# A change to a kernel

A Trainium2 kernel in raw Bass. Each change is traced through the code before it is run; then its result is given, and at the end why.

## The inputs

From the reference program:

~~~python
D_MODEL = 1024
BATCH = 1
SEQ = 512
DEPTH = 1
ATTN_HEADS = 8
ATTN_KV_HEADS = 2
ATTN_HEAD_DIM = 64
Q_PER_KV = ATTN_HEADS // ATTN_KV_HEADS
WINDOW = 128
ATTN_BLOCK = WINDOW
ATTN_WIDTH = ATTN_HEADS * ATTN_HEAD_DIM
KV_WIDTH = ATTN_KV_HEADS * ATTN_HEAD_DIM
HGRN_HEADS = 4
HGRN_KEY_DIM = 128
HGRN_VAL_DIM = 128
HGRN_WIDTH = HGRN_HEADS * HGRN_VAL_DIM
HGRN_KEY_WIDTH = HGRN_HEADS * HGRN_KEY_DIM
HGRN_CHUNK = 32
MIX_WIDTH = ATTN_WIDTH + HGRN_WIDTH
IN_SPLITS = [ATTN_WIDTH, KV_WIDTH, KV_WIDTH, HGRN_KEY_WIDTH, HGRN_KEY_WIDTH, HGRN_WIDTH, HGRN_WIDTH]
IN_WIDTH = sum(IN_SPLITS)
N_GROUPS = 4
EXPERTS_PER_GROUP = 8
N_EXPERTS = N_GROUPS * EXPERTS_PER_GROUP
TOP_K = 2
EXPERT_FF = D_MODEL // 4
NORM_EPS = 1e-6
NEG_INF = -1e30
CTX_LEN = 256
GRID_W = 64
SGU_WIDTH = 1024
SGU_GROUPS = 8
SGU_GROUP_DIM = SGU_WIDTH // SGU_GROUPS
CHUNK = 128
TINY_DIM = 64
ATTN_BLOCK_2 = 128
ROPE_BASE = 10000.0
NA_HEADS = 16
NA_HEAD_DIM = 32
NA_WIDTH = NA_HEADS * NA_HEAD_DIM
def setup_inputs(seed=0):
    out = dict(first_inputs(seed))
    for name, value in second_inputs(seed + 1).items():
        if name != "x":
            out[name + "_2"] = value
    return out
def setup_inputs(seed=0):
    import zlib
    import numpy as np
    out = dict(_drawn_inputs(seed))
    spreads = {}
    factors = {'ln1_pre': 2.955,
     'ln1_post': 3.207,
     'ln2_post': 13.303,
     'attn_out_norm': 3.31,
     'hgrn_lb': 8.0,
     'hgrn_out_norm': 3.701,
     'b_router_group': 8.0,
     'b_router_expert': 3.698,
     'b_in_2': 15.474,
     'sgu_ln_b_2': 82.647,
     'na_rpb_2': 29.793,
     'attn_sinks': 8.0,
     'ctx_2': 25.84,
     'b_ada_2': 3.023,
     'sgu_ln_g_2': 9.554,
     'sgu_b_s_2': 9.303,
     'c_ctx_2': 6.795,
     'tiny_w_o_2': 3.37,
     'b_router_2': 3.001}
    for name, (base, spread) in spreads.items():
        noise = np.random.default_rng([zlib.crc32(name.encode()), seed]).standard_normal(out[name].shape)
        drawn = base * np.exp(spread * noise) if base else spread * noise
        out[name] = __import__('jax').numpy.asarray(drawn.astype(out[name].dtype))
    for name, factor in factors.items():
        out[name] = (out[name] * factor).astype(out[name].dtype)
    return out
~~~

## The kernel

This version passes the check below. Parts that the changes do not touch are left out, as marked.

~~~python
import concourse.bass as bass
from concourse import mybir
from contextlib import ExitStack
F32 = mybir.dt.float32
F32R = mybir.dt.float32r
BF16 = mybir.dt.bfloat16
I32 = mybir.dt.int32
U32 = mybir.dt.uint32
ALU = mybir.AluOpType
ACT = mybir.ActivationFunctionType
AXX = mybir.AxisListType.X
EPS = 1e-6
# ... lines 13 to 37 left out
    def up(self, who, *key, by=1):
        self.count[who] = self.count.get(who, 0) + by
        if self.book.counting:
            assert key not in self.at, (self.name, key)
            self.at[key] = (who, self.count[who])
        assert self.at[key] == (who, self.count[who])
        return self.book.sem(f"{self.name}_{who}"), by
    def to(self, *key):
        if self.book.counting:
            return None, 0
        who, value = self.at[key]
        return self.book.sem(f"{self.name}_{who}"), value
# ... lines 50 to 52 left out
    def wait_ge(self, sem, value):
        if sem is not None and self.seen.get(id(sem), 0) < value:
            self.eng.wait_ge(sem, value)
            self.seen[id(sem)] = value
class Slot:
    def __init__(self, ring, at, ap, free, name):
        self.ring, self.at, self.ap, self.free, self.name = ring, at, ap, free, name
    def up(self):
        return self.ring.stage.up(f"slot{self.ring.lane.get(self.at, self.at)}", *self.name, by=16)
# ... lines 62 to 70 left out
        self.order = list(range(len(self.bufs)))
    def turn(self, stage, key, out, order=None):
        order = self.order if order is None else order
        at = order.pop(0)
        order.append(at)
        free = [st.to(*key) for st, key in self.until[at]]
        self.until[at] = [(stage, out)]
        self.table[(stage.name, key)] = at
        return Slot(self, at, self.bufs[at], free, (stage.name,) + key)
    def of(self, stage, *key):
        at = self.table.get((stage.name, key), 0) if self.book.counting else self.table[(stage.name, key)]
        return Slot(self, at, self.bufs[at], None, (stage.name,) + key)
def cut(ap, k):
    return ap.rearrange("p (a b) -> p a b", a=k)
def bc(ap, shape):
    return ap.broadcast_to(shape)
def build(nc, a, out):
    ctx = ExitStack()
    with ctx:
# ... lines 90 to 94 left out
        banks = Ring(book, "bank", psum)
# ... lines 96 to 108 left out
        X = mem(4096)
# ... lines 110 to 114 left out
        SCR = mem(4096)
# ... lines 116 to 120 left out
        ident = mem(128)
# ... lines 122 to 156 left out
        nmix, nffn, bada2, binc = vec2[:, 16:24], vec2[:, 24:32], vec2[:, 32:80], vec2[:, 80:126]
# ... lines 158 to 174 left out
        HP2 = [[v[:, k, :] for k in range(8)] for v in (H2HI, H2LO)]
        W2S = halves("b", 2 * 2048)
# ... lines 177 to 189 left out
        def pe_mm(pe, pairs, o, start=True, stop=True, check=False):
            for i, (l, r) in enumerate(pairs):
                z = pe.matmul(o, l, r, start=start and i == 0, stop=stop and i == len(pairs) - 1, skip_group_check=check)
            return z
        def dve_rstd(dve, w, st, tag, ss, r, width):
            dve.tensor_scalar(r, ss, 1.0 / width, EPS, ALU.mult, ALU.add).then_inc(*st.up("dve", tag, "ms"))
            w.wait_ge(*st.to(tag, "root"))
            dve.reciprocal(r, r).then_inc(*st.up("dve", tag, "rstd"))
        def act_root(act, w, st, tag, r):
            w.wait_ge(*st.to(tag, "ms"))
            act.activation(r, r, ACT.Sqrt).then_inc(*st.up("act", tag, "root"))
        def act_squares(act, w, st, tag, views, junk, ss, need):
            for i, v in enumerate(views):
                w.wait_ge(*need(i))
                if i:
                    w.wait_ge(*st.to(tag, "sq", i - 1))
                act.activation(junk, v, ACT.Square, accum_out=ss[:, i:i + 1]).then_inc(*st.up("act", tag, "sq", i))
        def pe_turn(pe, w, st, tag, k, srcs, out, nt=4, order=None):
# ... lines 208 to 213 left out
        def sp_weight(sp, w, st, i, src, n, out, order=None):
# ... lines 215 to 218 left out
        def act_hi(act, w, st, i, q, W, n, need=()):
            s = ring.of(st, "w", i)
            w.wait_ge(*s.landed)
            for key in need:
                w.wait_ge(*key)
            if i:
                w.wait_ge(*st.to("mm", i - 1, q))
            act.activation(W[q][0][:, 0:n // 2], s.ap[:, q * (n // 2):(q + 1) * (n // 2)], ACT.Copy).then_inc(
                *st.up("act", "hi", i, q))
        def dve_lo(dve, w, st, i, q, W, n):
            s = ring.of(st, "w", i)
            w.wait_ge(*s.landed)
            w.wait_ge(*st.to("hi", i, q))
            hi, lo = (v[:, 0:n // 2] for v in W[q])
            dve.tensor_tensor(lo, s.ap[:, q * (n // 2):(q + 1) * (n // 2)], hi.bitcast(F32), ALU.subtract).then_inc(
                *st.up("dve", "lo", i, q))
# ... lines 235 to 237 left out
        def pe_feat(pe, w, st, i, q, js, W, H, n=2048, order=None):
            wh, wl = (cut(v[:, 0:n // 2], 4) for v in W[q])
            w.wait_ge(*st.to("lo", i, q))
            for j in js:
                b = banks.turn(st, ("f", i, j), ("out", i, j), order) if q == 0 else banks.of(st, "f", i, j)
                if q == 0:
                    for f in b.free:
                        w.wait_ge(*f)
                c = slice(j * 128, (j + 1) * 128)
                pairs = []
                for k in range(4):
                    pairs += three((wh[:, k, c], wl[:, k, c]), (H[0][4 * q + k], H[1][4 * q + k]))
                z = pe_mm(pe, pairs, b.ap, q == 0, q == 1, True)
            return z
        def pe_tokm(pe, w, st, i, q, c0, c1, W, H, bias=None, n=2048, order=None, between=None, need=None):
# ... lines 253 to 291 left out
        ADA = [(a["ada1"], MOD1, bada1, 1), (a["ada2"], MOD2, bada2, 2)]
# ... lines 293 to 305 left out
        def sp_ada(sp, w, n, order=None):
# ... lines 307 to 312 left out
        def pe_ada(pe, w, n, order=None):
# ... lines 314 to 336 left out
        def pe_ada_fold(pe, w, n, order=None):
# ... lines 338 to 344 left out
        def dve_ada(dve, w, n):
            layer, sec, half = PAIRS[n]
            _, MOD, bias, width = ADA[layer]
# ... lines 348 to 355 left out
        def dve_spread(dve, w, st, tag, layer, sec, G, need=()):
            dve_diag(dve, w, st, tag, layer, sec, G, need)
            dve_spread_rows(dve, w, st, tag, G)
        def dve_diag(dve, w, st, tag, layer, sec, G, need=()):
# ... lines 360 to 372 left out
        def pe_spread(pe, w, st, tag, G, order=None):
# ... lines 374 to 411 left out
        def act_norm_split(act, w, st, G, S, H, ks):
            w.wait_ge(*st.to("G", ks[0] // 4))
            for k in ks:
                if k % 2 == 0:
# ... lines 416 to 418 left out
                    act.activation(split_full(k), banks.of(st, "n", "T", k).ap, ACT.Identity, bias=S[:, k:k + 1],
                                   scale=G[:, k:k + 1]).then_inc(*st.up("act", "full", k))
# ... lines 421 to 461 left out
        lbm, e0, e1, lb, oml = (small[:, 16 + 4 * i:20 + 4 * i] for i in range(5))
# ... lines 463 to 495 left out
        PP = [cut(slots[3], 8), cut(slots[4], 8)]
# ... lines 497 to 838 left out
        def pe_turn1(pe, w, n):
            P = PP[n % 2]
# ... lines 841 to 1032 left out
        def pe_tile_turn(pe, w, st, t, xn, nt=4):
# ... lines 1034 to 1052 left out
        def pe_tile_major(pe, w, st, t, halves=range(2)):
# ... lines 1054 to 1085 left out
        def act_wo_squares(act, w, t):
            for half in range(2):
                w.wait_ge(*wo.to("r", t, half))
                act.activation(scr3[:, t, half * 512:half * 512 + 512], banks.of(wo, "r", t, half).ap, ACT.Square,
                               accum_out=sqs(t)[:, half:half + 1]).then_inc(*wo.up("act", "sq", t, half))
# ... lines 1091 to 1097 left out
        def act_tile_cols(act, w, st, t, G, S, dst):
# ... lines 1099 to 1102 left out
            for k in range(4):
                act.activation(dst(k, t), b[:, k * 128:(k + 1) * 128], ACT.Identity, bias=S[:, k:k + 1],
                               scale=G[:, k:k + 1]).then_inc(*st.up("act", *(("h", t, 0) if k == 3 else ("h0", t, k))))
# ... lines 1106 to 1115 left out
        def act_tile_major(act, w, st, t, H, halves=range(2)):
# ... lines 1117 to 1319 left out
        PBT = [tensor_at(f"pb{i}", 1024, BF16, at + 512 * i) for i in range(NP4)]
# ... lines 1321 to 1439 left out
        def dve_mask(dve, w, x, q):
            st, P = x.st, PBT[q % NP4]
# ... lines 1442 to 1475 left out
        def dve_rows(dve, w, x, q):
            st, v, s1 = x.st, number_view(banks.of(x.st, "nr", q)), S1T[q % 2]
# ... lines 1478 to 1544 left out
        def pe_gate(pe, w, x, e):
            st = x.st
            s0, s1 = ring.of(st, "gu", e, 0), ring.of(st, "gu", e, 1)
            w0, w1_ = cut(s0.ap, 4), cut(s1.ap, 4)
            X = XB[e % 2]
# ... lines 1550 to 2065 left out
        nx, nc_, l2 = stage("nx"), stage("nc"), stage("l2")
# ... lines 2067 to 2070 left out
        UT = cut(take(4096), 8)
# ... lines 2072 to 2076 left out
        TT = cut(take(768), 4)
        TTC = cut(take(128), 2)
        TQ, TK, TKC = take(512), take(512), take(256)
        CXT = cut(ACC[:, 0:2048], 2)
        VN = acc3
        BIN_AT = at
        BIN = take(1728)
        GB = cut(SCR[:, 0:2048], 2)
        WSQ = cut(SCR[:, 2048:3072], 8)
# ... lines 2086 to 2089 left out
        PBUF = [take(768) for _ in range(3)]
        PTB = [cut(take(768), 6) for _ in range(2)]
        PTB2 = [cut(take(768), 6) for _ in range(2)]
        JUNK = take(1024)
        TO = take(256)
# ... lines 2095 to 2098 left out
        L2 = ("late", 4)
# ... lines 2100 to 2153 left out
        def act_l2(act, w):
            w.wait_ge(*fa.st.to("over"))
            act.dma_start(BIN[0:1, 0:1216], a["bin_row"][:, 0:1216]).then_inc(*l2.up("bin", "bin", 0, by=16))
            act.dma_start(BIN[0:1, 1216:1728], a["bin_row"][:, 1216:1728]).then_inc(*l2.up("bin", "bin", 1, by=16))
            for t in range(4):
                w.wait_ge(*ca.to("sum", t))
                act.activation(scr3[:, t, :], sum1(t), ACT.Square, accum_out=small[:, t:t + 1]).then_inc(*ca.up("act", "sq", t))
# ... lines 2161 to 2165 left out
                act.activation(scr3[:, t, :], x3[:, t, :], ACT.Square, accum_out=small[:, 12 + t:13 + t]).then_inc(
# ... lines 2167 to 2170 left out
                w.wait_ge(*nx.to(("n", t), "rstd"))
                act.activation(scr3[:, t, :], x3[:, t, :], ACT.Copy, scale=small[:, 40 + t:41 + t]).then_inc(*nx.up("act", "xn", t))
                if t == 1:
                    w.wait_ge(*w2.to("ctx0", 4))
                    act.activation(TKC[0:64, :], banks.of(w2, "ck", 4).ap[0:64, 0:256], ACT.Identity,
                                   bias=binc[0:64, 45:46]).then_inc(*w2.up("act", "ckout", 4))
# ... lines 2177 to 2184 left out
            for i, (dst, src) in enumerate(late):
                act.dma_start(dst, src).then_inc(*l2.up("late", "late", i, by=16))
            act.activation(cut(TWO[64:72, :], 8), bc(ident[64:72, 64:72].unsqueeze(2), [8, 8, 128]), ACT.Copy).then_inc(
                *l2.up("act", "eight"))
            w.wait_ge(*ca.to("y", 3))
            for i in (11, 12):
                for j in range(2):
                    c = (2 * (i - 9) + j) % 4
                    w.wait_ge(*w2.to(*(("ctx", i) if j else ("ctx0", i))))
                    act.activation(NKC[:, c, :], banks.of(w2, "ck", i, j).ap[:, 0:256], ACT.Identity,
                                   bias=binc[:, 8 + 2 * (i - 9) + j:9 + 2 * (i - 9) + j]).then_inc(*w2.up("act", "ckout", i, j))
        def act_hi_part(act, w, t, half):
# ... lines 2197 to 2200 left out
            act.activation(H2HI[:, ks, t * 128:(t + 1) * 128], cut(XT[t % 2], 8)[:, ks, :], ACT.Copy).then_inc(
# ... lines 2202 to 2215 left out
        def dve_l2(dve, w):
# ... lines 2217 to 2219 left out
            for t in range(4):
                rr = small[:, 8 + t:9 + t]
                w.wait_ge(*ca.to("sq", t))
                dve_rstd(dve, w, ca, ("a", t), small[:, t:t + 1], rr, 1024)
                w.wait_ge(*ca.to(("a", t), "rstd"))
# ... lines 2225 to 2239 left out
                elif t == 2:
                    w.wait_ge(*w2.to("ctx", 4))
                    dve.tensor_copy(TTC, cut(banks.of(w2, "cv", 4).ap[:, 0:128], 2)).then_inc(*w2.up("dve", "cvout", 4))
# ... lines 2243 to 2246 left out
        def dve_sum1(dve, w, t):
            s = ring.of(ca, "rows", t)
            w.wait_ge(*s.landed)
            dve.tensor_tensor(sum1(t), s.ap[:, 0:1024], s.ap[:, 1024:2048], ALU.add).then_inc(*ca.up("dve", "sum", t))
        def dve_split(dve, w, t):
# ... lines 2252 to 2255 left out
            dve.tensor_tensor(H2LO[:, :, ts_], cut(XT[t % 2], 8), H2HI[:, :, ts_].bitcast(F32), ALU.subtract).then_inc(
                *nx.up("dve", "hlo", t))
        w2 = stage("w2")
# ... lines 2259 to 2263 left out
        def width2(i):
            return 1536 if i == 4 else 2048
# ... lines 2266 to 2278 left out
        def act_hi2(act, w, i):
            for q in range(2):
                act_hi(act, w, w2, i, q, W2S, width2(i))
        def dve_lo2(dve, w, i):
            for q in range(2):
                dve_lo(dve, w, w2, i, q, W2S, width2(i))
        def pe_w2_feat(pe, w, i):
            for q in range(2):
                pe_feat(pe, w, w2, i, q, (0, 1), W2S, HP2).then_inc(*w2.up("pe", "mm", i, q))
        def pe_w2_tokm(pe, w, i, m, bias, need=None, order=None):
            for q in range(2):
                pe_tokm(pe, w, w2, i, q, 0, m, W2S, HP2, bias, width2(i), order, need=need).then_inc(*w2.up("pe", "mm", i, q))
# ... lines 2291 to 2300 left out
        def pe_ctx_tokm(pe, w, i):
            wv = ctx_weights(w, i)
            b = ctx_bank(w, ("cv", i), ("cvout", i))
            for tt in range(2):
                z = pe_mm(pe, [(HC[:, k, tt * 128:(tt + 1) * 128], wv[:, k, :]) for k in range(8)], b[:, tt * 256:(tt + 1) * 256])
            z.then_inc(*w2.up("pe", "ctx", i))
        def pe_ctx_feat(pe, w, i, js=range(2)):
            wv = ctx_weights(w, i)
            for j in js:
                b = ctx_bank(w, ("ck", i, j), ("ckout", i, j))
                pe_mm(pe, [(wv[:, k, j * 128:(j + 1) * 128], HC[:, k, :]) for k in range(8)], b[:, 0:256]).then_inc(
                    *w2.up("pe", *(("ctx", i) if j else ("ctx0", i))))
        def pe_ctx_tiny(pe, w):
            wv = ctx_weights(w, 4)
            b = ctx_bank(w, ("ck", 4), ("ckout", 4))
            pe_mm(pe, [(wv[:, k, 64:128], HC[:, k, :]) for k in range(8)], b[0:64, 0:256]).then_inc(*w2.up("pe", "ctx0", 4))
            b = ctx_bank(w, ("cv", 4), ("cvout", 4))
            w.wait_ge(*l2.to("bin", 1))
            for tt in range(2):
                z = pe_mm(pe, [(HC[:, k, tt * 128:(tt + 1) * 128], wv[:, k, 128:192]) for k in range(8)]
# ... lines 2321 to 2327 left out
        def act_v(act, w):
            for i in range(5):
                act_hi2(act, w, i + 1)
                if i < 4:
                    w.wait_ge(*w2.to("mm", i, 1))
                    for tp in range(2):
                        act.activation(VN[:, 2 * tp:2 * tp + 2, i * 256:(i + 1) * 256], cut(banks.of(w2, "t", i, tp).ap, 2),
                                       ACT.Gelu).then_inc(*w2.up("act", "tout", i, tp))
        def dve_v(dve, w):
            for i in range(5):
                dve_lo2(dve, w, i + 1)
            w.wait_ge(*w2.to("mm", 4, 1))
            for tp in range(2):
                dve.tensor_copy(TT[:, 2 * tp:2 * tp + 2, :], cut(banks.of(w2, "t", 4, tp).ap[:, 0:384], 2)).then_inc(
                    *w2.up("dve", "tout", 4, tp))
            dve_rope(dve, w)
        ro = stage("ro")
        RO = [PBUF[0][:, 0:256], PBUF[0][:, 256:512]]
        def dve_rope(dve, w):
            cs = rope[:, 0:128].rearrange("p (t a i) -> p t a i", t=4, a=2)
            sn = rope[:, 128:256].rearrange("p (t a i) -> p t a i", t=4, a=2)
            p1 = PBUF[1][:, 0:128].rearrange("p (t a i) -> p t a i", t=4, a=2)
            p2 = PBUF[1][:, 128:256].rearrange("p (t a i) -> p t a i", t=4, a=2)
            w.wait_ge(*w2.to("tout", 4, 1))
            w.wait_ge(*ld.to(*ROWS))
            for q in range(2):
                xv = TT[:, :, 64 * q:64 * q + 64].rearrange("p t (a s i) -> p t a s i", a=2, s=2)
# ... lines 2355 to 2357 left out
                    w.wait_ge(*ro.to("turned", 0, 1))
                dve.tensor_tensor(p1, x1, cs, ALU.mult).then_inc(*ro.up("dve", "x1c", q))
                dve.tensor_tensor(p2, x2, sn, ALU.mult).then_inc(*ro.up("dve", "x2s", q))
                w.wait_ge(*ro.to("x2s", q))
                dve.tensor_tensor(o1, p1, p2, ALU.subtract).then_inc(*ro.up("dve", "turned", q, 0))
                w.wait_ge(*ro.to("turned", q, 0))
                dve.tensor_tensor(p1, x2, cs, ALU.mult).then_inc(*ro.up("dve", "x2c", q))
                dve.tensor_tensor(p2, x1, sn, ALU.mult).then_inc(*ro.up("dve", "x1s", q))
                w.wait_ge(*ro.to("x1s", q))
# ... lines 2367 to 2539 stand in the diff
                b = banks.turn(sg, ("mm", g), ("oa", g))
                for f in b.free:
                    w.wait_ge(*f)
                w.wait_ge(*lnst.to("vn", 3))
                w.wait_ge(*ta.to("wst", 1))
                cols = slice(g * 128, (g + 1) * 128)
                w.wait_ge(*l2.to("eight"))
                w.wait_ge(*ta.to("totT"))
                pe.matmul(b.ap, TWO[0:72, cols], TQ[0:72, :], start=True, stop=False, skip_group_check=True)
                for n in range(4):
                    z = pe.matmul(b.ap[:, n * 128:(n + 1) * 128], VN[:, n, cols], WST[:, cols], start=False, stop=n == 3,
                                  skip_group_check=True)
                z.then_inc(*sg.up("pe", "mm", g))
        def dve_sg(dve, w):
            w.wait_ge(*w2.to("out", 8, 1))
            for g in range(8):
                w.wait_ge(*sg.to("mm", g))
                dve.tensor_tensor(UT[:, g, :], UT[:, g, :], banks.of(sg, "mm", g).ap, ALU.mult).then_inc(*sg.up("dve", "oa", g))
        def pe_qkv(pe, w):
            for i in range(9, 13):
                pe_w2_feat(pe, w, i)
# ... lines 2561 to 2566 left out
            for i in (13, 14):
                pe_w2_feat(pe, w, i)
# ... lines 2569 to 2573 left out
        def act_queries(act, c, b, col):
            b = by_rows(b)
            act.activation(NQ[:, c, 0:256].rearrange("p (g k x) -> p k g x", g=2, k=8),
                           b[:, :, 0:48].rearrange("p k (g z) -> p k g z", g=2)[:, :, :, 0:16], ACT.Identity, bias=col)
            act.activation(by_rows(NQ[:, c, 256:384]), b[:, :, 48:64], ACT.Identity, bias=col)
            return act.activation(NQ[:, c, 384:512].rearrange("p (s k x) -> p k s x", s=2, k=8),
                                  b[:, :, 0:48].rearrange("p k (g z) -> p k g z", g=2)[:, :, :, 16:24], ACT.Identity, bias=col)
        def act_qkv(act, w):
            w.wait_ge(*sg.to("mm", 7))
            for i in range(9, 15):
                act_hi2(act, w, i + 1)
                w.wait_ge(*w2.to("mm", i, 1))
                if i >= 13:
                    for j in range(2):
                        c, b = 2 * (i - 13) + j, by_rows(banks.of(w2, "f", i, j).ap)
                        act.activation(VT[:, c, 0:512].rearrange("p (s k x) -> p k s x", s=2, k=8),
                                       b.rearrange("p k (s x) -> p k s x", s=2), ACT.Copy)
                        act.activation(by_rows(VT[:, c, 512:768]), b[:, :, 16:48], ACT.Copy).then_inc(*w2.up("act", "out", i, j))
                    continue
                for j in range(2):
                    c = (2 * (i - 9) + j) % 4
                    col = binc[:, 8 + 2 * (i - 9) + j:9 + 2 * (i - 9) + j]
                    b = banks.of(w2, "f", i, j).ap
                    (act_queries(act, c, b, col) if i < 11 else act.activation(NK[:, c, :], b, ACT.Identity, bias=col)).then_inc(
                        *w2.up("act", "out", i, j))
        def dve_qkv(dve, w):
            w.wait_ge(*sg.to("mm", 7))
# ... lines 2601 to 2637 left out
        def pool_na(pool, w):
            nb = a["nabias"].rearrange("h q n -> q h n")
            for n in range(NG):
                c, m = n // 4, n % 4
                if n >= 2:
                    w.wait_ge(*na.to("e1", n - 2, 3))
                else:
                    w.wait_ge(*sg.to("mm", 7))
                at_ = 0
# ... lines 2647 to 2687 left out
        def pe_values(pe, w, n):
# ... lines 2689 to 2695 left out
            w.wait_ge(*w2.to("cvout", 14))
# ... lines 2697 to 2721 left out
        def pe_na(pe, w):
            NS_[:], NT_[:], NO_[:], NG_[:] = [0, 1, 2, 3], [4, 5], [6], [7]
            w.wait_ge(*w2.to("ckout", 12, 1))
            w.wait_ge(*w2.to("cvout", 14))
            w.wait_ge(*w2.to("out", 12, 1))
            for n in range(NG + 1):
# ... lines 2728 to 2737 left out
                else:
                    for q in range(2):
                        pe_feat(pe, w, w2, 19, q, (0, 1), W2S, HP2, order=NS_).then_inc(*w2.up("pe", "mm", 19, q))
# ... lines 2741 to 2749 left out
        def pe_part(pe, w, n):
            b_, j, step = part(n)
            i, js = 15 + b_, slice(j * 128, (j + 1) * 128)
            if step < 2:
# ... lines 2754 to 2763 left out
                pe_mm(pe, pairs, b.ap, q == 0, q == 1, True).then_inc(*w2.up("pe", "mm" if j else "mm0", i, q))
# ... lines 2765 to 2806 left out
        def act_exponent(act, w, n, r):
            P, st = P8[4 * (n % 2) + r], stN[n % 2]
# ... lines 2809 to 2850 left out
        def dve_scaled(dve, w, n, r):
            P, st = P8[4 * (n % 2) + r], stN[n % 2]
# ... lines 2853 to 2963 left out
        ws = take(4)
# ... lines 2965 to 2975 left out
        def dve_v2(dve, w):
# ... lines 2977 to 3009 left out
            dve.tensor_reduce(ws, mk, AXX, ALU.add).then_inc(*n3.up("dve", "total"))
            w.wait_ge(*n3.to("total"))
            dve.reciprocal(ws, ws).then_inc(*n3.up("dve", "inv"))
            w.wait_ge(*n3.to("inv"))
            dve.tensor_scalar(ws, ws, 2.5, None, ALU.mult).then_inc(*n3.up("dve", "ws"))
            w.wait_ge(*n3.to("ws"))
            dve.tensor_tensor(w2v, mk, bc(ws.unsqueeze(2), [128, 4, 64]), ALU.mult).then_inc(*n3.up("dve", "w"))
# ... lines 3017 to 3029 left out
        def pe_sh(pe, w):
# ... lines 3031 to 3033 left out
            for j in range(2):
                for q in range(2):
# ... lines 3036 to 3042 left out
                    pe_mm(pe, [(wv[:, k, j * 128:(j + 1) * 128], ht3[:, k, :]) for k in range(8)], b.ap).then_inc(
# ... lines 3044 to 3095 left out
        def act_xb(act, w):
# ... lines 3097 to 3100 left out
            for t in range(4):
                w.wait_ge(*cb.to("x", t))
                if t:
                    w.wait_ge(*cb.to("sq", t - 1))
                act.activation(XBALL[:, 0:1024], x3[:, t, :], ACT.Square, accum_out=ssx[:, t:t + 1]).then_inc(
                    *cb.up("act", "sq", t))
                if t:
                    act_root(act, w, cb, ("f", t - 1), rx[:, t - 1:t])
            act_root(act, w, cb, ("f", 3), rx[:, 3:4])
        def dve_xb(dve, w):
            dve_experts(dve, w, xb, fb)
            dve_further(dve, w, xb, fb)
            for t in range(4):
# ... lines 3114 to 3119 left out
                for half in range(2):
                    oh = o[:, half * 512:half * 512 + 512]
                    dve.tensor_tensor(oh, oh, banks.of(cb, "sum", t, half).ap, ALU.add).then_inc(*cb.up("dve", "joined", t, half))
# ... lines 3123 to 3130 left out
        def dve_finish(dve, w, t):
            w.wait_ge(*cb.to("sq", t))
            dve_rstd(dve, w, cb, ("f", t), ssx[:, t:t + 1], rx[:, t:t + 1], 1024)
            w.wait_ge(*cb.to(("f", t), "rstd"))
# ... lines 3135 to 3139 left out
            w.wait_ge(*n3.to("hrows", 3))
            pool_experts(pool, w, xb, fb)
            pool_further(pool, w, xb, fb)
        def pe_program(pe):
            w = Waits(pe)
            pe_start(pe, w)
            pe_win1(pe, w)
            pe_wo(pe, w)
            pe_xa(pe, w)
# ... lines 3149 to 3155 stand in the diff
            pe_gates(pe, w)
            pe_v2(pe, w)
            pe_sh(pe, w)
            pe_xb(pe, w)
        def act_program(act):
            w = Waits(act)
            act_start(act, w)
            act_win1(act, w)
            act_wo(act, w)
            act_router1(act, w)
            act_xa(act, w)
# ... lines 3167 to 3173 stand in the diff
            act_v2(act, w)
            act_sh(act, w)
            act_xb(act, w)
        def dve_program(dve):
            w = Waits(dve)
            dve_start(dve, w)
            dve_win1(dve, w)
            dve_wo(dve, w)
            dve_n2(dve, w)
            dve_xa(dve, w)
# ... lines 3184 to 3190 stand in the diff
            dve_gates(dve, w)
            dve_v2(dve, w)
            dve_sh(dve, w)
            dve_xb(dve, w)
        def pool_program(pool):
            w = Waits(pool)
            pool_first(pool, w)
            pool_rows1(pool, w)
            pool_xa(pool, w)
# ... lines 3200 to 3218 left out
        for st in book.stages:
# ... lines 3220 to 3238 left out
def _lay(i):
# ... lines 3240 to 3258 left out
    binc = np.concatenate([cols(bin2[0:1024]), cols(bin2[2240:3264]), cols(bin2[3776:5824]),
# ... lines 3260 to 3276 left out
    inv = (f(10000.0) ** (-np.arange(16, dtype=f) / f(16))).astype(f)
# ... lines 3278 to 3349 left out
~~~

## The check

Each version is built for the chip and then run in the instruction-level simulator with its race detector on. The run must end, and the outputs must be finite and agree with the reference within bounds. A version can fail by a data race, a semaphore race, a deadlock, NaN or inf, wrong values, a read of memory that it has not written, or a refusal by the build. The simulator fills memory that was never written with NaN and refuses most reads of bytes that still belong to an earlier tile.

## Change 1, to the kernel above

~~~diff
--- before.py
+++ after.py
@@ -2367,173 +2367,238 @@
                 dve.tensor_tensor(o2, p1, p2, ALU.add).then_inc(*ro.up("dve", "turned", q, 1))
         lnst = stage("ln")
         s1, mu, s2, r2 = (small[:, 4 * i:4 * i + 4] for i in range(4))
-        def pe_u(pe, w):
-            for i in range(5, 9):
-                if i == 8:
-                    pe_ta_turned(pe, w)
-                pe_w2_feat(pe, w, i)
-        def act_u(act, w):
-            for i in range(5, 9):
-                act_hi2(act, w, i + 1)
-                w.wait_ge(*w2.to("mm", i, 1))
-                for j in range(2):
-                    c = 2 * (i - 5) + j
-                    act.activation(UT[:, c, :], banks.of(w2, "f", i, j).ap, ACT.Gelu, bias=binc[:, c:c + 1]).then_inc(
-                        *w2.up("act", "out", i, j))
-                if i == 6:
-                    act_squares(act, w, lnst, "n", [VN[:, t, :] for t in range(4)], JUNK, s2, lambda t: lnst.to("centred", t))
-                if i == 7:
-                    act_root(act, w, lnst, "n", r2)
-        def dve_u(dve, w):
-            for i in range(5, 9):
-                if i < 8:
-                    dve_lo2(dve, w, i + 1)
-                if i == 5:
-                    w.wait_ge(*w2.to("tout", 3, 1))
-                    for t in range(4):
-                        dve.tensor_reduce(s1[:, t:t + 1], VN[:, t, :], AXX, ALU.add).then_inc(*lnst.up("dve", "sum", t))
-                    w.wait_ge(*lnst.to("sum", 3))
-                    dve.tensor_scalar(mu, s1, 1.0 / 1024, None, ALU.mult).then_inc(*lnst.up("dve", "mean"))
-                elif i == 6:
-                    w.wait_ge(*lnst.to("mean"))
-                    for t in range(4):
-                        dve.tensor_scalar(VN[:, t, :], VN[:, t, :], mu[:, t:t + 1], None, ALU.subtract).then_inc(
-                            *lnst.up("dve", "centred", t))
-                else:
-                    if i == 7:
-                        w.wait_ge(*lnst.to("n", "sq", 3))
-                        dve_rstd(dve, w, lnst, "n", s2, r2, 1024)
-                        w.wait_ge(*lnst.to("n", "rstd"))
-                        w.wait_ge(*l2.to(*L2))
-                    for t in ((0, 1) if i == 7 else (2, 3)):
-                        dve.scalar_tensor_tensor(VN[:, t, :], VN[:, t, :], r2[:, t:t + 1], GB[:, 0, :], ALU.mult, ALU.mult).then_inc(
-                            *lnst.up("dve", "scaled", t))
-                        w.wait_ge(*lnst.to("scaled", t))
-                        dve.tensor_tensor(VN[:, t, :], VN[:, t, :], GB[:, 1, :], ALU.add).then_inc(*lnst.up("dve", "vn", t))
-                    if i == 8:
-                        dve_ta_turned(dve, w)
-                        dve_lo2(dve, w, 9)
         ta = stage("ta")
         stat = [small[:, 64 + 4 * i:68 + 4 * i] for i in range(3)]
         WST = JUNK
-        TS, TT_, TO_ = [0, 1, 2, 3], [4, 5, 6], [7]
+        UB, TS, TT_ = [0, 1, 2, 3], [4, 5], [6, 7]
+        def pe_u(pe, w):
+            UB[:], TS[:], TT_[:] = [0, 1, 2, 3], [4, 5], [6, 7]
+            for i in range(5, 9):
+                for q in range(2):
+                    for j in range(2):
+                        z = pe_feat(pe, w, w2, i, q, (j,), W2S, HP2, order=UB)
+                        if j:
+                            z.then_inc(*w2.up("pe", "mm", i, q))
+                        pe_ta_piece(pe, w, 4 * (i - 6) + 2 * q + j)
+        def pe_ta_piece(pe, w, at_):
+            if at_ == -2:
+                pe_ta_turned(pe, w)
+            elif at_ in (0, 2, 4, 6):
+                pe_ta_scores(pe, w, at_ // 2)
+                if at_:
+                    pe_ta_turns(pe, w, at_ // 2 - 1)
+            elif at_ == 8:
+                pe_ta_turns(pe, w, 3)
+                pe_ta_ready(pe, w, 0)
+            elif at_ in (3, 5, 7, 9):
+                pe_ta_out(pe, w, (at_ - 3) // 2)
+                if at_ == 9:
+                    pe_ta_ready(pe, w, 1)
+            elif at_ == 10:
+                pe_ta_total(pe, w)
         def pe_ta_turned(pe, w):
             for q in range(2):
-                b = banks.turn(ta, ("q", q), ("tq", q))
+                b = banks.turn(ta, ("q", q), ("tq", q), TS)
                 for f in b.free:
                     w.wait_ge(*f)
                 w.wait_ge(*ro.to("turned", q, 1))
                 for t in range(4):
                     z = pe.transpose(b.ap[0:64, t * 128:(t + 1) * 128], RO[q][:, t * 64:(t + 1) * 64], ident)
                 z.then_inc(*ta.up("pe", "q", q))
-        def dve_ta_turned(dve, w):
-            for q in range(2):
-                w.wait_ge(*ta.to("q", q))
-                dve.tensor_copy((TQ if q == 0 else TK)[0:64, :], banks.of(ta, "q", q).ap[0:64, :]).then_inc(*ta.up("dve", "tq", q))
-        def pe_ta_ready(pe, w):
-            for half in range(2):
-                b = banks.turn(ta, ("ws", half), ("wst", half))
-                for f in b.free:
-                    w.wait_ge(*f)
-                w.wait_ge(*l2.to(*L2))
-                for g in range(4):
-                    z = pe.transpose(b.ap[:, g * 128:(g + 1) * 128], WSQ[:, 4 * half + g, :], ident)
-                z.then_inc(*ta.up("pe", "ws", half))
-        def pe_ta(pe, w):
-            pe_ta_ready(pe, w)
-            TS[:], TT_[:], TO_[:] = [0, 1, 2, 3], [4, 5, 6], [7]
-            w.wait_ge(*ta.to("tq", 1))
-            w.wait_ge(*w2.to("ckout", 4))
-            w.wait_ge(*w2.to("cvout", 4))
-            for i in range(6):
-                if i < 4:
-                    b1, b2 = banks.turn(ta, ("s1", i), ("e1", i), TS), banks.turn(ta, ("s2", i), ("e2", i), TS)
-                    for f in b1.free + b2.free:
-                        w.wait_ge(*f)
-                    q = TQ[0:64, i * 128:(i + 1) * 128]
-                    pe.matmul(b1.ap, q, TK[0:64, :], start=True, stop=True).then_inc(*ta.up("pe", "s1", i))
-                    pe.matmul(b2.ap[:, 0:256], q, TKC[0:64, :], start=True, stop=True).then_inc(*ta.up("pe", "s2", i))
-                if 1 <= i <= 4:
-                    k = i - 1
-                    b1, b2 = banks.turn(ta, ("t1", k), ("pt1", k), TT_), banks.turn(ta, ("t2", k), ("pt2", k), TT_)
-                    for f in b1.free + b2.free:
-                        w.wait_ge(*f)
-                    w.wait_ge(*ta.to("exp", k))
-                    for c in range(6):
-                        bb = b1 if c < 4 else b2
-                        z = pe.transpose(bb.ap[:, c % 4 * 128:(c % 4 + 1) * 128], PBUF[k % 3][:, c * 128:(c + 1) * 128], ident)
-                    z.then_inc(*ta.up("pe", "t", k))
-                if i >= 2:
-                    k = i - 2
-                    b = banks.turn(ta, ("o", k), ("to", k), TO_)
-                    for f in b.free:
-                        w.wait_ge(*f)
-                    w.wait_ge(*ta.to("pt1", k))
-                    w.wait_ge(*ta.to("pt2", k))
-                    pe_mm(pe, [(PTB[k % 2][:, c, :], TT[:, c, 128:192] if c < 4 else TTC[:, c - 4, :]) for c in range(6)],
-                          b.ap[:, 0:64]).then_inc(*ta.up("pe", "o", k))
-            b = banks.turn(ta, ("tot",), ("totT",))
+        def pe_ta_ready(pe, w, half):
+            b = banks.turn(ta, ("ws", half), ("wst", half), TS)
+            for f in b.free:
+                w.wait_ge(*f)
+            w.wait_ge(*l2.to(*L2))
+            for g in range(4):
+                z = pe.transpose(b.ap[:, g * 128:(g + 1) * 128], WSQ[:, 4 * half + g, :], ident)
+            z.then_inc(*ta.up("pe", "ws", half))
+        def pe_ta_scores(pe, w, i):
+            if i == 0:
+                w.wait_ge(*ta.to("tq", 1))
+                w.wait_ge(*w2.to("ckout", 4))
+                w.wait_ge(*w2.to("cvout", 4))
+            b1, b2 = banks.turn(ta, ("s1", i), ("e1", i), TS), banks.turn(ta, ("s2", i), ("e2", i), TS)
+            for f in b1.free + b2.free:
+                w.wait_ge(*f)
+            q = TQ[0:64, i * 128:(i + 1) * 128]
+            pe.matmul(b1.ap, q, TK[0:64, :], start=True, stop=True).then_inc(*ta.up("pe", "s1", i))
+            pe.matmul(b2.ap[:, 0:256], q, TKC[0:64, :], start=True, stop=True).then_inc(*ta.up("pe", "s2", i))
+        def pe_ta_turns(pe, w, k):
+            b1, b2 = banks.turn(ta, ("t1", k), ("pt1", k), TT_), banks.turn(ta, ("t2", k), ("pt2", k), TT_)
+            for f in b1.free + b2.free:
+                w.wait_ge(*f)
+            w.wait_ge(*ta.to("exp", k))
+            for c in range(6):
+                bb = b1 if c < 4 else b2
+                z = pe.transpose(bb.ap[:, c % 4 * 128:(c % 4 + 1) * 128], PBUF[k % 3][:, c * 128:(c + 1) * 128], ident)
+            z.then_inc(*ta.up("pe", "t", k))
+        def pe_ta_out(pe, w, k):
+            b = banks.turn(ta, ("o", k), ("to", k), TT_)
+            for f in b.free:
+                w.wait_ge(*f)
+            w.wait_ge(*ta.to("pt1", k))
+            w.wait_ge(*ta.to("pt2", k))
+            pe_mm(pe, [(PTB[k % 2][:, c, :], TT[:, c, 128:192] if c < 4 else TTC[:, c - 4, :]) for c in range(6)],
+                  b.ap[:, 0:64]).then_inc(*ta.up("pe", "o", k))
+        def pe_ta_total(pe, w):
+            b = banks.turn(ta, ("tot",), ("totT",), TT_)
             for f in b.free:
                 w.wait_ge(*f)
             w.wait_ge(*ta.to("to", 3))
             for t in range(4):
                 z = pe.transpose(b.ap[0:64, t * 128:(t + 1) * 128], TO[:, t * 64:(t + 1) * 64], ident)
             z.then_inc(*ta.up("pe", "tot"))
-        def act_ta(act, w):
-            w.wait_ge(*lnst.to("vn", 3))
-            for half in range(2):
-                w.wait_ge(*ta.to("ws", half))
-                act.activation(WST[:, half * 512:(half + 1) * 512], banks.of(ta, "ws", half).ap, ACT.Copy).then_inc(
-                    *ta.up("act", "wst", half))
-            for i in range(5):
-                if i < 4:
-                    P, st = PBUF[i % 3], stat[i % 3]
-                    if i >= 3:
-                        w.wait_ge(*ta.to("t", i - 3))
-                    else:
-                        w.wait_ge(*ta.to("q", 1))
-                    w.wait_ge(*ta.to("s2", i))
-                    act.activation(P[:, 512:768], banks.of(ta, "s2", i).ap[:, 0:256], ACT.Copy, scale=0.125).then_inc(
-                        *ta.up("act", "e2", i))
-                    w.wait_ge(*ta.to("neg", i))
-                    act.activation(P, P, ACT.Exp, bias=st[:, 1:2], accum_out=st[:, 2:3]).then_inc(*ta.up("act", "exp", i))
-                if i >= 1:
-                    k = i - 1
-                    w.wait_ge(*ta.to("t", k))
-                    if k >= 2:
-                        w.wait_ge(*ta.to("o", k - 2))
-                    act.activation(PTB[k % 2][:, 0:4, :], cut(banks.of(ta, "t1", k).ap, 4), ACT.Copy).then_inc(*ta.up("act", "pt1", k))
-        def dve_ta(dve, w):
-            for i in range(6):
-                if i < 4:
-                    P, st = PBUF[i % 3], stat[i % 3]
-                    if i >= 3:
-                        w.wait_ge(*ta.to("t", i - 3))
-                        w.wait_ge(*ta.to("exp", i - 3))
-                    w.wait_ge(*ta.to("s1", i))
-                    dve.tensor_scalar(P[:, 0:512], banks.of(ta, "s1", i).ap, 0.125, None, ALU.mult).then_inc(*ta.up("dve", "e1", i))
-                    w.wait_ge(*ta.to("e1", i))
-                    w.wait_ge(*ta.to("e2", i))
-                    dve.tensor_reduce(st[:, 0:1], P, AXX, ALU.max).then_inc(*ta.up("dve", "max", i))
-                    w.wait_ge(*ta.to("max", i))
-                    dve.tensor_scalar(st[:, 1:2], st[:, 0:1], -1.0, None, ALU.mult).then_inc(*ta.up("dve", "neg", i))
-                if 1 <= i <= 4:
-                    k = i - 1
-                    w.wait_ge(*ta.to("t", k))
-                    if k >= 2:
-                        w.wait_ge(*ta.to("o", k - 2))
-                    dve.tensor_copy(PTB[k % 2][:, 4:6, :], cut(banks.of(ta, "t2", k).ap[:, 0:256], 2)).then_inc(*ta.up("dve", "pt2", k))
-                if i >= 2:
-                    k = i - 2
-                    st = stat[k % 3]
-                    w.wait_ge(*ta.to("exp", k))
-                    dve.reciprocal(st[:, 3:4], st[:, 2:3]).then_inc(*ta.up("dve", "inv", k))
-                    w.wait_ge(*ta.to("inv", k))
-                    w.wait_ge(*ta.to("o", k))
-                    dve.tensor_scalar(TO[:, k * 64:(k + 1) * 64], banks.of(ta, "o", k).ap[:, 0:64], st[:, 3:4], None,
-                                      ALU.mult).then_inc(*ta.up("dve", "to", k))
+        def act_u_hi(act, w, i, q):
+            act_hi(act, w, w2, i, q, W2S, width2(i))
+        def act_u_out(act, w, i):
+            w.wait_ge(*w2.to("mm", i, 1))
+            for j in range(2):
+                c = 2 * (i - 5) + j
+                act.activation(UT[:, c, :], banks.of(w2, "f", i, j).ap, ACT.Gelu, bias=binc[:, c:c + 1]).then_inc(
+                    *w2.up("act", "out", i, j))
+        def act_ln_square(act, w, t):
+            w.wait_ge(*lnst.to("centred", t))
+            if t:
+                w.wait_ge(*lnst.to("n", "sq", t - 1))
+            act.activation(JUNK, VN[:, t, :], ACT.Square, accum_out=s2[:, t:t + 1]).then_inc(*lnst.up("act", "n", "sq", t))
+        def act_ta_context(act, w, i):
+            if i >= 3:
+                w.wait_ge(*ta.to("t", i - 3))
+            else:
+                w.wait_ge(*ta.to("q", 1))
+            w.wait_ge(*ta.to("s2", i))
+            act.activation(PBUF[i % 3][:, 512:768], banks.of(ta, "s2", i).ap[:, 0:256], ACT.Copy, scale=0.125).then_inc(
+                *ta.up("act", "e2", i))
+        def act_ta_exp(act, w, i):
+            P, st = PBUF[i % 3], stat[i % 3]
+            w.wait_ge(*ta.to("neg", i))
+            act.activation(P, P, ACT.Exp, bias=st[:, 1:2], accum_out=st[:, 2:3]).then_inc(*ta.up("act", "exp", i))
+        def act_ta_turned(act, w, k):
+            w.wait_ge(*ta.to("t", k))
+            if k >= 2:
+                w.wait_ge(*ta.to("o", k - 2))
+            act.activation(PTB[k % 2][:, 0:4, :], cut(banks.of(ta, "t1", k).ap, 4), ACT.Copy).then_inc(*ta.up("act", "pt1", k))
+        def act_ta_ready(act, w, half):
+            w.wait_ge(*lnst.to("n", "sq", 3))
+            w.wait_ge(*ta.to("ws", half))
+            act.activation(WST[:, half * 512:(half + 1) * 512], banks.of(ta, "ws", half).ap, ACT.Copy).then_inc(
+                *ta.up("act", "wst", half))
+        def act_u(act, w):
+            act_u_hi(act, w, 6, 0)
+            act_u_hi(act, w, 6, 1)
+            act_u_out(act, w, 5)
+            act_ln_square(act, w, 0)
+            act_ta_context(act, w, 0)
+            act_ln_square(act, w, 1)
+            act_ta_exp(act, w, 0)
+            act_u_hi(act, w, 7, 0)
+            act_ln_square(act, w, 2)
+            act_ta_context(act, w, 1)
+            act_ta_turned(act, w, 0)
+            act_ln_square(act, w, 3)
+            act_ta_exp(act, w, 1)
+            act_root(act, w, lnst, "n", r2)
+            act_u_hi(act, w, 7, 1)
+            act_u_out(act, w, 6)
+            act_ta_context(act, w, 2)
+            act_ta_turned(act, w, 1)
+            act_ta_exp(act, w, 2)
+            act_u_hi(act, w, 8, 0)
+            act_ta_context(act, w, 3)
+            act_ta_turned(act, w, 2)
+            act_ta_exp(act, w, 3)
+            act_u_hi(act, w, 8, 1)
+            act_u_out(act, w, 7)
+            act_ta_turned(act, w, 3)
+            act_ta_ready(act, w, 0)
+            act_u_hi(act, w, 9, 0)
+            act_ta_ready(act, w, 1)
+            act_u_hi(act, w, 9, 1)
+            act_u_out(act, w, 8)
+        def dve_u_lo(dve, w, i, q):
+            dve_lo(dve, w, w2, i, q, W2S, width2(i))
+        def dve_ta_turned(dve, w, q):
+            w.wait_ge(*ta.to("q", q))
+            dve.tensor_copy((TQ if q == 0 else TK)[0:64, :], banks.of(ta, "q", q).ap[0:64, :]).then_inc(*ta.up("dve", "tq", q))
+        def dve_ln_mean(dve, w):
+            w.wait_ge(*w2.to("tout", 3, 1))
+            for t in range(4):
+                dve.tensor_reduce(s1[:, t:t + 1], VN[:, t, :], AXX, ALU.add).then_inc(*lnst.up("dve", "sum", t))
+            w.wait_ge(*lnst.to("sum", 3))
+            dve.tensor_scalar(mu, s1, 1.0 / 1024, None, ALU.mult).then_inc(*lnst.up("dve", "mean"))
+        def dve_ln_centre(dve, w):
+            w.wait_ge(*lnst.to("mean"))
+            for t in range(4):
+                dve.tensor_scalar(VN[:, t, :], VN[:, t, :], mu[:, t:t + 1], None, ALU.subtract).then_inc(
+                    *lnst.up("dve", "centred", t))
+        def dve_ln_root(dve, w):
+            w.wait_ge(*lnst.to("n", "sq", 3))
+            dve_rstd(dve, w, lnst, "n", s2, r2, 1024)
+            w.wait_ge(*lnst.to("n", "rstd"))
+            w.wait_ge(*l2.to(*L2))
+        def dve_ln_out(dve, w, t):
+            dve.scalar_tensor_tensor(VN[:, t, :], VN[:, t, :], r2[:, t:t + 1], GB[:, 0, :], ALU.mult, ALU.mult).then_inc(
+                *lnst.up("dve", "scaled", t))
+            w.wait_ge(*lnst.to("scaled", t))
+            dve.tensor_tensor(VN[:, t, :], VN[:, t, :], GB[:, 1, :], ALU.add).then_inc(*lnst.up("dve", "vn", t))
+        def dve_ta_most(dve, w, i):
+            P, st = PBUF[i % 3], stat[i % 3]
+            if i >= 3:
+                w.wait_ge(*ta.to("t", i - 3))
+                w.wait_ge(*ta.to("exp", i - 3))
+            w.wait_ge(*ta.to("s1", i))
+            dve.tensor_scalar(P[:, 0:512], banks.of(ta, "s1", i).ap, 0.125, None, ALU.mult).then_inc(*ta.up("dve", "e1", i))
+            w.wait_ge(*ta.to("e1", i))
+            w.wait_ge(*ta.to("e2", i))
+            dve.tensor_reduce(st[:, 0:1], P, AXX, ALU.max).then_inc(*ta.up("dve", "max", i))
+            w.wait_ge(*ta.to("max", i))
+            dve.tensor_scalar(st[:, 1:2], st[:, 0:1], -1.0, None, ALU.mult).then_inc(*ta.up("dve", "neg", i))
+        def dve_ta_context(dve, w, k):
+            w.wait_ge(*ta.to("t", k))
+            if k >= 2:
+                w.wait_ge(*ta.to("o", k - 2))
+            dve.tensor_copy(PTB[k % 2][:, 4:6, :], cut(banks.of(ta, "t2", k).ap[:, 0:256], 2)).then_inc(*ta.up("dve", "pt2", k))
+        def dve_ta_out(dve, w, k):
+            st = stat[k % 3]
+            w.wait_ge(*ta.to("exp", k))
+            dve.reciprocal(st[:, 3:4], st[:, 2:3]).then_inc(*ta.up("dve", "inv", k))
+            w.wait_ge(*ta.to("inv", k))
+            w.wait_ge(*ta.to("o", k))
+            dve.tensor_scalar(TO[:, k * 64:(k + 1) * 64], banks.of(ta, "o", k).ap[:, 0:64], st[:, 3:4], None,
+                              ALU.mult).then_inc(*ta.up("dve", "to", k))
+        def dve_u(dve, w):
+            dve_ln_mean(dve, w)
+            dve_u_lo(dve, w, 6, 0)
+            dve_ln_centre(dve, w)
+            dve_ta_turned(dve, w, 0)
+            dve_ta_turned(dve, w, 1)
+            dve_u_lo(dve, w, 6, 1)
+            dve_ta_most(dve, w, 0)
+            dve_u_lo(dve, w, 7, 0)
+            dve_ta_context(dve, w, 0)
+            dve_ta_most(dve, w, 1)
+            dve_u_lo(dve, w, 7, 1)
+            dve_ta_out(dve, w, 0)
+            dve_ln_root(dve, w)
+            dve_ln_out(dve, w, 0)
+            dve_ta_context(dve, w, 1)
+            dve_ta_most(dve, w, 2)
+            dve_u_lo(dve, w, 8, 0)
+            dve_ta_out(dve, w, 1)
+            dve_ln_out(dve, w, 1)
+            dve_ta_context(dve, w, 2)
+            dve_ta_most(dve, w, 3)
+            dve_u_lo(dve, w, 8, 1)
+            dve_ta_out(dve, w, 2)
+            dve_ln_out(dve, w, 2)
+            dve_ta_context(dve, w, 3)
+            dve_u_lo(dve, w, 9, 0)
+            dve_ta_out(dve, w, 3)
+            dve_ln_out(dve, w, 3)
             w.wait_ge(*ta.to("tot"))
             dve.tensor_copy(TQ[0:64, :], banks.of(ta, "tot").ap[0:64, :]).then_inc(*ta.up("dve", "totT"))
+            dve_u_lo(dve, w, 9, 1)
         sg = stage("sg")
         def pe_sg(pe, w):
             for g in range(8):
@@ -3149,7 +3214,6 @@
             pe_l2(pe, w)
             pe_v(pe, w)
             pe_u(pe, w)
-            pe_ta(pe, w)
             pe_sg(pe, w)
             pe_qkv(pe, w)
             pe_na(pe, w)
@@ -3167,7 +3231,6 @@
             act_l2(act, w)
             act_v(act, w)
             act_u(act, w)
-            act_ta(act, w)
             act_qkv(act, w)
             act_na(act, w)
             act_gates(act, w)
@@ -3184,7 +3247,6 @@
             dve_l2(dve, w)
             dve_v(dve, w)
             dve_u(dve, w)
-            dve_ta(dve, w)
             dve_sg(dve, w)
             dve_qkv(dve, w)
             dve_na(dve, w)
~~~

### Trace

**Step 1. The diff, hunk by hunk.**
- Old `pe_u`, `act_u`, `dve_u` are replaced. They used W2S, UT, VN, JUNK, `small` 0:16 and default-order banks.
- `UB, TS, TT_` become `[0,1,2,3]`, `[4,5]`, `[6,7]`. `TO_` disappears.
- New `pe_u` calls `pe_feat` with one j at a time and places `pe_ta_piece` after each call.
- `pe_ta` is cut into `pe_ta_scores`, `pe_ta_turns`, `pe_ta_out`, `pe_ta_total` and `pe_ta_ready(half)`.
- `act_u` and `dve_u` become flat lists that interleave the weight splits, the layer norm (`lnst`) and the attention (`ta`).
- The calls of `pe_ta`, `act_ta`, `dve_ta` are removed.

**Step 2. PE order.** With `at_ = 4*(i-6) + 2*q + j`, i=5 gives -4..-1, i=6 gives 0..3, i=7 gives 4..7, i=8 gives 8..11.
- i=5: mm 5,0; the q=1 j=0 matmuls; the turned piece (-2); mm 5,1.
- i=6: `lo 6,0`, scores 0, mm 6,0, `lo 6,1`, scores 1 and turns 0, mm 6,1, out 0.
- i=7: scores 2 and turns 1, mm 7,0, out 1, scores 3 and turns 2, mm 7,1, out 2.
- i=8: turns 3 and ready 0, mm 8,0, out 3 and ready 1, total, mm 8,1.

Only j=1 carries `then_inc` for `"mm", i, q`. TensorE matmuls complete in program order (the Trainium skill, TensorE page), so j=0 is covered by it.

**Step 3. Banks.** UB: i=5 takes 0,1; i=6 takes 2,3; i=7 takes 0,1 and waits for `out 5,j`; i=8 takes 2,3 and waits for `out 6,j`. TS: q0→4, q1→5, each s1→4, each s2→5, ws0→4, ws1→5; the frees are tq, e1, e2. TT_: t1_0→6, t2_0→7, o0→6, t1_1→7, t2_1→6 (free is `to 0`), o1→7, t1_2→6, t2_2→7 (free is `to 1`), o2→6, t1_3→7, t2_3→6 (free is `to 2`), o3→7, tot→6 (free is `pt2 3`). Each reuse waits for its last reader through `b.free`. No conflict appears among these banks.

**Step 4. Does moving the attention earlier race on shared buffers?**
- PBUF[0][:, 0:512] is RO. `dve_ta_most(0)` overwrites it after `s1 0`, which PE issues behind the q transposes. ACT's context copy writes 512:768 only. Closed by `w.wait_ge(*ta.to("s1", i))`.
- PBUF[1][:, 0:256] holds rope's p1 and p2. DVE has waited for `q 1` by then, and PE raised that after `ro.to("turned", 1, 1)`. Closed.
- JUNK is both the squares' junk and WST. The removed `vn 3` wait is replaced by `w.wait_ge(*lnst.to("n", "sq", 3))`, and the only earlier uses printed in this phase are the squares. Ordered.
- TQ is rewritten after `tot`, which follows every scores matmul on PE.
- `stat` lies at `small` 64:76, apart from 0:16. Unseen users of those columns cannot be judged.

**Step 5. Can the three queues advance together? First trips.** ACT: `hi 6,0` needs mm 5,0; `hi 6,1` and out 5 need mm 5,1; PE supplies both, given `lo 5,*` from `dve_v`. DVE: mean, `lo 6,0`, centre, tq 0, tq 1, `lo 6,1`. ACT: square 0 has `centred 0`; context 0 needs `s2 0`, which PE gives after tq 1 and `lo 6,0`. DVE `most 0` has s1 0 and e2 0 and raises neg 0. ACT: square 1, exp 0. All proceed.

**Step 6. Middle trip.** ACT next: `hi 7,0` needs mm 6,0, available. DVE `lo 7,0` follows. ACT square 2 is ready, and context 1 needs s2 1 (PE scores 1, free after e1 0 and e2 0). PE turns 0 needs exp 0. ACT `turned 0` needs t 0. DVE `context 0` raises pt2 0. DVE `most 1` needs s1 1 and e2 1 and raises neg 1. ACT square 3, then exp 1 on neg 1. PE reaches mm 6,1, then out 0 on pt1 0 and pt2 0. Everything still moves, and `exp 1` and `o 0` are both raised.

**Step 7. The next entries.** ACT's list continues:
`act_root(act, w, lnst, "n", r2)`
`act_u_hi(act, w, 7, 1)`
DVE's list after `dve_ta_most(dve, w, 1)` continues:
`dve_u_lo(dve, w, 7, 1)`
`dve_ta_out(dve, w, 0)`
`dve_ln_root(dve, w)`

What does `act_root` wait for? `w.wait_ge(*st.to(tag, "ms"))`. The only increment for `lnst ("n","ms")` is the first line of `dve_rstd`, called from `dve_ln_root`. What precedes it on DVE? `dve_lo` for (7,1), with `w.wait_ge(*st.to("hi", i, q))`. That key is raised only by `act_hi` for (7,1), which stands after `act_root` on ACT.

**Step 8. Could a wait be met by another increment?** `up` counts per stage and engine in program order. `hi 7,1` is a value of `w2_act` above `hi 7,0`; out 6 and the later splits come after it on the same queue. `ms` is a value of `ln_dve` above the four `centred` increments; later increments of that semaphore are `rstd`, `scaled` and `vn`, all behind `dve_lo(7,1)`. Does `Waits.seen` skip either? It skips only values already awaited: ACT has waited for at most `centred 3` on `ln_dve`, and DVE for `hi 7,0` on `w2_act`. Neither wait is skipped, and a queue does not step past its own wait. ACT waits for DVE and DVE for ACT on every schedule.

**Step 9. How did the old order avoid this?** Old `act_u` ran `act_hi2(8)` before `act_root` at i=7, and old `dve_u` ran `dve_lo2(8)` before `dve_rstd`. The split was always handed over before the root. The new ACT list puts root ahead of hi 7,1, while the DVE list keeps lo 7,1 ahead of the root. PE meanwhile issues scores 2 (e1 1 and e2 1 are there), but stops in turns 1: t2_1 on bank 6 needs `to 0`, which sits behind DVE's stalled split.

**Step 10. Remaining places.** Later entries, such as ready 0 before hi 9,0 and total before the last matmuls, are never reached. The new helpers' operands are those of the removed code, so no new engine rule is touched. `TO_` has no printed use left.

**Step 11. Weighing.** Buffers and banks up to the stall are ordered by printed waits. The circle `act_root` → `ms` → `dve_lo(7,1)` → `hi 7,1` → `act_root` is independent of timing. The forecast is a deadlock in the layer-norm root of the u phase, found when the simulator stops.

Verdict before the run: it deadlocks (chance of passing: 2 in 100).

### Result

The version deadlocked.

~~~text
DeadlockException: Deadlock detected!
simulate(): machine quiescent with 17 timeline(s) still parked — deadlock:
  core 0 I-13381: parked on SemWait { wait: SyncWait { sync_type: semaphore, id: 176, ant_name: Some("ln_dve"), wait_mode: sem_ge_imm, wait_value: Some(10), wait_reg: None }, receive_overhead_ns: 8 }
  core 0 I-16250: parked on SemWait { wait: SyncWait { sync_type: semaphore, id: 170, ant_name: Some("w2_act"), wait_mode: sem_ge_imm, wait_value: Some(31), wait_reg: None }, receive_overhead_ns: 7 }
  core 0 I-19046: parked on SemWait { wait: SyncWait { sync_type: semaphore, id: 178, ant_name: Some("sg_pe"), wait_mode: sem_ge_imm, wait_value: Some(8), wait_reg: None }, receive_overhead_ns: 8 }
[cut]
~~~

## Trying a fix

Step 7 found it. `ln_dve` 10 is `ms`, after four sums, the mean and four centred; `w2_act` 31 is likely `hi 7,1`. `sg_pe` 8, `mm 7`, is downstream; the rest is cut. ACT must raise `hi 7,1` before it waits for `ms`.

~~~diff
--- before.py
+++ after.py
@@ -2499,6 +2499,6 @@
             act_ln_square(act, w, 3)
             act_ta_exp(act, w, 1)
+            act_u_hi(act, w, 7, 1)
             act_root(act, w, lnst, "n", r2)
-            act_u_hi(act, w, 7, 1)
             act_u_out(act, w, 6)
             act_ta_context(act, w, 2)
~~~

`hi 7,1` needs only `mm 6,1`, which PE reaches after turns 0. DVE then passes `lo 7,1`, raises `to 0` and `ms`, and ACT takes the root. Followed through `lo 9,1`, the later splits, turns and outputs each find their producers ahead. No operand or count total changes. The remaining risk is a race over left-out buffers or columns that the stall hid; it weighs little against the closed circle. Chance of passing: 88 in 100.

The patched version passed the check.

The run confirms that the swap breaks the circle of waits; the patched version was not run on a chip. It cures the fault and adds no wait. The root now stands behind `hi 7,1`, which gives up the root's place ahead of that split. The try's "needs only `mm 6,1`" holds at that place: `act_hi` also names `s.landed`, but ACT has already waited for that at `hi 7,0`. The try's reading of `w2_act` 31 rests partly on left-out lines. No second place needs the swap.

## Why change 1 failed

The deciding rule comes from the code: each queue stops at its own wait, so an increment listed behind that wait cannot serve what the wait depends on. Before the change, each engine's own list put the whole split (`act_hi2` or `dve_lo2` for 8) ahead of its part of the root. A chip would hang too (not run); the Trainium skill's page on debugging hangs lists an unsatisfiable set of semaphore waits as a cause.

The trace in hindsight. The forecast was right, by the real cause. Step 7 decided it by setting the two instruction lists side by side, and step 8 ruled out the `seen` skip and any foreign increment. Step 9's account of the old order also holds. Step 4 left the other users of `small` 64:76 open, since those lines are not printed; the deadlock does not test that, but the patched version keeps the same layout and passed. The entries that step 10 called unreached were reached in that run, and no second fault showed.

To carry over. When loops on two engines are flattened into hand-ordered lists, check each handoff pair in both directions: if one engine's wait precedes its own increment, the other engine must not need that increment before it raises what the first waits for.
